# A change to a kernel

A Trainium2 kernel in Tile. Each change is traced through the code before it is run; then its result is given, and at the end why.

## The inputs

From the reference program:

~~~python
D_MODEL = 1024
BATCH = 1
SEQ = 512
DEPTH = 2
HEAD_DIM = 64
N_HEADS = D_MODEL // HEAD_DIM
SB_HEADS = N_HEADS // 2
NSA_HEADS = N_HEADS - SB_HEADS
NSA_KV_GROUPS = 2
FOX_HEADS = N_HEADS
CMP_LEN = 32
CMP_STRIDE = 16
SEL_LEN = 64
SEL_TOP = 16
WINDOW = 512
N_BRANCH = 3
Q_BLOCK = 128
ROPE_THETA = 500000.0
ROT_DIM = HEAD_DIM // 4
D_FF = 256 * ((8 * D_MODEL // 3 + 255) // 256)
CONV_WIDTH = 3
NORM_EPS = 1e-6
N_EVEN = (DEPTH + 1) // 2
N_ODD = DEPTH // 2
SB_W = SB_HEADS * HEAD_DIM
NSA_QW = NSA_HEADS * HEAD_DIM
NSA_KVW = NSA_KV_GROUPS * HEAD_DIM
EVEN_SPLITS = (SB_W, SB_W, SB_W, NSA_QW) + (NSA_KVW,) * 6 + (NSA_HEADS * N_BRANCH,)
EVEN_IN = sum(EVEN_SPLITS)
FOX_W = FOX_HEADS * HEAD_DIM
ODD_SPLITS = (FOX_W, FOX_W, FOX_W, FOX_HEADS)
ODD_IN = sum(ODD_SPLITS)
kernel_name = 'hybrid_stickbreak_nsa_fox_convffn'
_drawn_inputs = setup_inputs
def setup_inputs(seed: int = 0) -> dict:
    key = jax.random.key(seed)
    k = jax.random.split(key, 17)
    def nrm(kk, shape, scale):
        return jax.random.normal(kk, shape, jnp.float32) * scale
    d = D_MODEL
    lc = CMP_LEN * HEAD_DIM
    return {
        'x': nrm(k[0], (BATCH, SEQ, d), 1.0),
        'attn_norm': 1.0 + nrm(k[1], (DEPTH, d), 0.02),
        'ffn_norm': 1.0 + nrm(k[2], (DEPTH, d), 0.02),
        'ev_w_in': nrm(k[3], (N_EVEN, d, EVEN_IN), d ** -0.5),
        'ev_cmp_pos_k': nrm(k[4], (N_EVEN, CMP_LEN, HEAD_DIM), 0.2),
        'ev_cmp_pos_v': nrm(k[5], (N_EVEN, CMP_LEN, HEAD_DIM), 0.2),
        'ev_cmp_w_k': nrm(k[6], (N_EVEN, lc, HEAD_DIM), lc ** -0.5),
        'ev_cmp_w_v': nrm(k[7], (N_EVEN, lc, HEAD_DIM), lc ** -0.5),
        'ev_w_out': nrm(k[8], (N_EVEN, SB_W + NSA_QW, d), (SB_W + NSA_QW) ** -0.5),
        'od_w_in': nrm(k[9], (N_ODD, d, ODD_IN), d ** -0.5),
        'od_b_f': 2.0 + nrm(k[10], (N_ODD, FOX_HEADS), 0.5),
        'od_w_out': nrm(k[11], (N_ODD, FOX_W, d), FOX_W ** -0.5),
        'ffn_w_in': nrm(k[12], (DEPTH, d, 2 * D_FF), d ** -0.5),
        'ffn_conv_w': nrm(k[13], (DEPTH, CONV_WIDTH, D_FF), CONV_WIDTH ** -0.5),
        'ffn_conv_b': nrm(k[14], (DEPTH, D_FF), 0.02),
        'ffn_w_out': nrm(k[15], (DEPTH, D_FF, d), D_FF ** -0.5),
        'final_norm': 1.0 + nrm(k[16], (d,), 0.02),
    }
def setup_inputs(seed=0):
    import zlib
    import numpy as np
    out = dict(_drawn_inputs(seed))
    spreads = {}
    factors = {'attn_norm': 3.165,
     'ffn_norm': 2.782,
     'ev_cmp_pos_k': 8.0,
     'ffn_conv_b': 4.187,
     'final_norm': 2.864}
    for name, (base, spread) in spreads.items():
        noise = np.random.default_rng([zlib.crc32(name.encode()), seed]).standard_normal(out[name].shape)
        drawn = base * np.exp(spread * noise) if base else spread * noise
        out[name] = jnp.asarray(drawn.astype(out[name].dtype))
    for name, factor in factors.items():
        out[name] = (out[name] * factor).astype(out[name].dtype)
    return out
~~~

## The kernel

This version passes the check below. Parts that the changes do not touch are left out, as marked.

~~~python
import math
from contextlib import ExitStack
import numpy as np
import concourse.bass as bass
import concourse.tile as tile
from concourse import mybir
from concourse._compat import with_exitstack
F32 = mybir.dt.float32
F32R = mybir.dt.float32r
BF = mybir.dt.bfloat16
AF = mybir.ActivationFunctionType
ALU = mybir.AluOpType
AX = mybir.AxisListType
PSUM = bass.MemoryType.PSUM
P = 128
SEQ = 512
D = 1024
NK = D // P
NF = 22
NB = SEQ // P
NEG = -1.0e30
EPS = 1e-6
POFF = {0: 0, 1: 512, 3: 896, 2: 1024}
EOFF = [0, 128, 384, 768]
# ... lines 25 to 43 stand in the diff
    pe, act, dve, pool, sp = nc.tensor, nc.scalar, nc.vector, nc.gpsimd, nc.sync
    EP = ctx.enter_context
    cp = EP(tc.tile_pool(name="cp", bufs=1))
    xp = EP(tc.tile_pool(name="xp", bufs=1))
    wp = EP(tc.tile_pool(name="wp", bufs=2))
    pp = EP(tc.tile_pool(name="pp", bufs=2, space=PSUM))
    def mm(out, l, r, st, sp_):
        pe.matmul(out, l, r, start=st, stop=sp_)
    def table(last=None):
        if last is None:
            return act.preload_act_table_set("natural_log_exp_and_others").ins
        with tc.issue_after(last):
# ... lines 56 to 58 left out
    X = [xp.tile([P, SEQ], F32, name=f"x{c}") for c in range(NK)]
    XH = [xp.tile([P, SEQ], F32R, name=f"xh{c}") for c in range(NK)]
    XL = [xp.tile([P, SEQ], F32R, name=f"xl{c}") for c in range(NK)]
    ng = cp.tile([P, 5, NK], F32, name="ng")
    sp.dma_start(ng, A["ng"])
    for c in range(NK):
        sp.dma_start(X[c], A["x"][c])
    ident = cp.tile([P, P], F32, name="ident")
    identb = cp.tile([P, P], BF, name="identb")
    trib = cp.tile([P, P], BF, name="trib")
    mk = cp.tile([P, SEQ], F32, name="mk")
    ones = cp.tile([P, P], F32, name="ones")
    sp.dma_start(ident, A["ident"])
    sp.dma_start(mk, A["mk"])
    tri32 = wp.tile([P, P], F32, tag="tri32", bufs=1, name="tri32")
    sp.dma_start(tri32, A["tri"])
    sp.dma_start(ones, A["ones"])
    pool.tensor_copy(identb, ident)
    pool.tensor_copy(trib, tri32)
    conv = cp.tile([P, 2, NF, 4], F32, name="conv")
    sp.dma_start(conv, A["conv"])
    rstd = cp.tile([P, SEQ], F32, name="rstd")
    rtok = cp.tile([P, NB], F32, name="rtok")
    acc = cp.tile([P, SEQ], F32, name="acc")
    def weights(src, shape):
        w = wp.tile(shape, F32, tag="wraw", bufs=3, name="wraw")
        sp.dma_start(w, src)
        h = wp.tile(shape, F32R, tag="whi", bufs=2, name="whi")
        l = wp.tile(shape, F32R, tag="wlo", bufs=2, name="wlo")
        act.copy(h, w)
        dve.tensor_sub(l, w, h.bitcast(F32))
# ... lines 90 to 120 stand in the diff
        if c == 0:
            pool.tensor_copy(acc, sq)
        else:
            pool.tensor_add(acc, acc, sq)
        if not (final or hold):
            scale_x(c, layer)
    def scale_x(c, layer):
        g = ng[:, layer, c:c + 1]
        act.activation(XH[c], X[c], AF.Copy, scale=g)
        dve.scalar_tensor_tensor(XL[c], X[c], g, XH[c].bitcast(F32), op0=ALU.mult, op1=ALU.subtract)
    def feed_late(m, layer):
        feed(m, layer, hold=m >= NK - 2)
        if m == NK - 1:
            scale_x(NK - 2, layer)
            scale_x(NK - 1, layer)
    def inv_sqrt(r, ss, n):
        t = wp.tile([P, SEQ], F32, tag="sq", bufs=2, name="rs_t")
        u = wp.tile([P, SEQ], F32, tag="sq", bufs=2, name="rs_u")
        t, u = t[:, :n], u[:, :n]
        dve.tensor_scalar(t, ss, 1.0 / D, EPS, op0=ALU.mult, op1=ALU.add)
        act.activation(u, t, AF.Ln)
        act.activation(r, u, AF.Exp, scale=-0.5)
        dve.tensor_mul(u, r, r)
# ... lines 144 to 154 stand in the diff
    for c in range(NK):
        feed(c, 0)
    def split_q(qp, qf, name, rows=(0, 64)):
        qh = qp.tile([P, SEQ], F32R, tag="st_h", bufs=1, name="st_h")
        ql = qp.tile([P, SEQ], F32R, tag="st_l", bufs=1, name="st_l")
        act.copy(qh, qf)
        dve.tensor_sub(ql, qf, qh.bitcast(F32))
        q = qp.tile([P, 2, SEQ], F32R, tag="q2", bufs=2, name=name)
        for hd in range(2):
            for d0, s in ((rows[hd], qh), (64 - rows[hd], ql)):
                sp.dma_start(q[d0:d0 + 64, hd].bitcast(F32), s[hd * 64:hd * 64 + 64].bitcast(F32))
        return q
    def split_k(qp, kf, tag, bufs):
        kh = qp.tile([P, SEQ], F32R, tag="st_h", bufs=1, name="st_h")
        kl = qp.tile([P, SEQ], F32R, tag=tag + "l", bufs=bufs, name=tag + "l")
        act.copy(kh, kf)
        dve.tensor_sub(kl, kf, kh.bitcast(F32))
        k2 = qp.tile([P, 2, SEQ], F32R, tag=tag, bufs=bufs, name=tag)
        for hd in range(2):
            for d0 in (0, 64):
                sp.dma_start(k2[d0:d0 + 64, hd].bitcast(F32), kh[hd * 64:hd * 64 + 64].bitcast(F32))
        return k2, kl
    def evac(qp, ps, scale):
        f = qp.tile([P, SEQ], F32, tag="qf", bufs=2, name="qf")
        if scale == 1.0:
            dve.tensor_mul(f, ps, rstd)
        else:
            dve.scalar_tensor_tensor(f, ps, scale, rstd, op0=ALU.mult, op1=ALU.mult)
        return f
    def put_v(vt, h0, nh, tb, ps, c0):
        src = ps[:, c0:c0 + nh * 64].rearrange("p (h d) -> p h d", d=64)
        r = rtok[:, tb:tb + 1]
        act.activation(vt[:, h0:h0 + nh, tb, 0:64], src, AF.Copy, scale=r)
        dve.scalar_tensor_tensor(vt[:, h0:h0 + nh, tb, 64:128], src, r,
                                 vt[:, h0:h0 + nh, tb, 0:64].bitcast(F32),
                                 op0=ALU.mult, op1=ALU.subtract)
    def scores(ps, i, q, hd, k2, kl, kd, more=None):
        w = P * (i + 1)
        t = slice(i * P, i * P + P)
        r0 = 64 * kd
        mm(ps[:, 0:w], q[:, hd, t], k2[:, kd, 0:w], True, False)
# ... lines 196 to 218 stand in the diff
        act.copy(tmp[a:a + 64], o[b:b + 64])
        dve.tensor_add(of[a:a + 64], o[a:a + 64], tmp[a:a + 64])
# ... lines 221 to 286 stand in the diff
            ap = es.enter_context(tc.tile_pool(name="ap0", bufs=2))
            c0 = es.enter_context(tc.tile_pool(name="c0", bufs=1))
            rc = c0.tile([P, SEQ], F32, name="rc")
            rs = c0.tile([P, SEQ], F32, name="rs")
            sp.dma_start(rc, A["ropec"])
            sp.dma_start(rs, A["ropes"])
            OH = [c0.tile([P, SEQ], F32R, name=f"oh{c}") for c in range(NK - 2)] + XH[NK - 2:]
            OL = [c0.tile([P, SEQ], F32R, name=f"ol{c}") for c in range(NK - 2)] + XL[NK - 2:]
            gates = c0.tile([P, NB, 24], F32, name="gates")
            gate = c0.tile([P, 3, 8, NB], F32, name="gate")
            Q, K, VT = {}, {}, {}
            def rope(f):
                s = ap.tile([P, SEQ], F32, tag="lt", bufs=2, name="swp")
# ... lines 300 to 303 left out
                u = ap.tile([P, SEQ], F32, tag="lt", bufs=2, name="rp")
# ... lines 305 to 307 left out
            def q_use(key, rp):
                def use(ps):
                    f = evac(qp, ps, 0.125)
                    if rp:
                        rope(f)
                    Q[key] = (split_q(qp, f, "q2", (64 * (key[1] // 2),) * 2 if rp else (0, 64)), f)
                return use
            def k_use(key, rp, tag, bufs):
                def use(ps):
                    f = evac(qp, ps, 1.0)
                    if rp:
                        rope(f)
                    K[key] = split_k(qp, f, tag, bufs)
                return use
            def v_use(key, nh):
                vt = ap.tile([P, nh, NB, P], F32R, tag="vt", bufs=2, name="vt")
                VT[key] = vt
                def use(tb, ps):
                    put_v(vt, 0, nh, tb, ps, 0)
                    if key == "n":
                        act.activation(gates[:, tb], ps[:, 256:280], AF.Exp, scale=nrt[:, tb:tb + 1])
                return use
            U = A["wu0"]
# ... lines 331 to 354 stand in the diff
                    f = evac(qp, ps, 1.0)
                    t2 = ap.tile([P, 2, SEQ], F32, tag="e", bufs=2, name="t2")
                    for g in range(2):
                        sp.dma_start(t2[0:64, g], f[g * 64:g * 64 + 64])
                        sp.dma_start(t2[64:128, g, 0:SEQ - 1], f[g * 64:g * 64 + 64, 1:SEQ])
                    pt = c0.tile([P, 16], F32, name="pos" + key)
                    sp.dma_start(pt, A["pos" + key])
                    wc = ap.tile([P, 16, 64], F32, tag="ph", bufs=2, name="wc")
                    sp.dma_start(wc, A["wc" + key])
                    gt = ap.tile([P, 16, 2, 31], F32, tag="pl", bufs=2, name="gt")
                    for g in range(2):
                        for half in range(2):
                            v = t2[:, g, half * 16:half * 16 + 496]
# ... lines 368 to 374 stand in the diff
                            mm(ps2[0:64, 0:62], wc[:, lp], gg, lp == 0, lp == 15)
                        else:
                            mm(ps2[0:62, 0:64], gg, wc[:, lp], lp == 0, lp == 15)
                    if key == "k":
                        kc = c0.tile([64, 2, 31], F32, name="kc")
                        dve.tensor_copy(kc.rearrange("p g c -> p (g c)"), ps2[0:64, 0:62])
# ... lines 381 to 386 left out
                        sp.dma_start(tab, A["ctab"])
# ... lines 388 to 390 left out
                        bd = c0.tile([P, 2, 2, 32], F32, name="bd")
                        pool.memset(bd, 0.0)
                        for g in range(2):
                            for hh in range(2):
                                sp.dma_start(bd[hh * 64:hh * 64 + 64, g, hh, 0:31], kc[:, g])
                        T2["bd"] = bd
                    else:
                        vc = c0.tile([64, 64], F32, name="vc")
                        dve.tensor_copy(vc[0:62], ps2[0:62, 0:64])
                        vz = c0.tile([64, 2, 2, P], F32, name="vz")
                        pool.memset(vz, 0.0)
                        for g in range(2):
                            for hh in range(2):
                                sp.dma_start(vz[hh * 32:hh * 32 + 31, g, hh, 0:64], vc[g * 31:g * 31 + 31])
                        T2["vz"] = vz
                return use
            def make_gates():
                g = gates.rearrange("p t c -> p (t c)")
                dve.tensor_scalar(g, g, 1.0, None, op0=ALU.add)
                dve.reciprocal(g, g)
                dve.tensor_copy(gate.rearrange("p b h t -> p t h b"),
                                gates.rearrange("p t (h b) -> p t h b", b=3))
            cm = c0.tile([P, NB, 32], F32, name="cm")
# ... lines 414 to 481 stand in the diff
                    cw = conv[:, layer, c]
                    a = fp.tile([P, SEQ], F32, tag="a", bufs=2, name="a")
                    t = fp.tile([P, SEQ], F32, tag="tt", bufs=2, name="tt")
                    b = fp.tile([P, SEQ], F32, tag="b", bufs=2, name="b")
                    def use_a(ps):
                        dve.tensor_mul(a, ps, rstd)
                        act.activation(t, a, AF.Identity, bias=cw[:, 3:4], scale=cw[:, 2:3])
                        dve.scalar_tensor_tensor(t[:, 2:], a[:, :SEQ - 2], cw[:, 0:1], t[:, 2:], op0=ALU.mult, op1=ALU.add)
                        dve.scalar_tensor_tensor(t[:, 1:], a[:, :SEQ - 1], cw[:, 1:2], t[:, 1:], op0=ALU.mult, op1=ALU.add)
                        silu.append(act.activation(t, t, AF.Silu).ins)
                    def use_b(ps):
                        dve.tensor_mul(b, ps, rstd)
                        dve.tensor_mul(b, b, t)
                        gh = fp.tile([P, SEQ], F32R, tag="gh", bufs=14, name="gh")
                        gl = fp.tile([P, SEQ], F32R, tag="gl", bufs=14, name="gl")
                        act.copy(gh, b)
# ... lines 498 to 512 stand in the diff
            qp = es.enter_context(tc.tile_pool(name="qp1", bufs=2))
            ap = es.enter_context(tc.tile_pool(name="ap1", bufs=2))
            c1 = es.enter_context(tc.tile_pool(name="c1", bufs=1))
            OH = [c1.tile([P, SEQ], F32R, name=f"oh{c}") for c in range(NK - 2)] + XH[NK - 2:]
            OL = [c1.tile([P, SEQ], F32R, name=f"ol{c}") for c in range(NK - 2)] + XL[NK - 2:]
            bf = c1.tile([P, 16], F32, name="bf")
            sp.dma_start(bf, A["bf"])
            sel32 = c1.tile([P, 16], F32, name="sel32")
            sp.dma_start(sel32, A["sel"])
            sel = c1.tile([P, 16, P], F32R, name="sel")
            pool.tensor_copy(sel, sel32.unsqueeze(2).to_broadcast([P, 16, P]))
            lf = c1.tile([P, NB, P], F32, name="lf")
            pool.memset(lf, 0.0)
            ch = c1.tile([P, SEQ], F32R, name="ch")
            uo = c1.tile([P, SEQ], F32, name="uo")
            sp.dma_start(uo, A["uo"])
            Q, K, VT = {}, {}, {}
            U = A["wu1"]
            def q_use(key):
                def use(ps):
                    Q[key] = split_q(qp, evac(qp, ps, 0.125), "q2")
                return use
            def k_use(key):
                def use(ps):
                    K[key] = split_k(qp, evac(qp, ps, 1.0), "k2", 2)
                return use
            def v_use(g):
                vt = ap.tile([P, 4, NB, P], F32R, tag="vt", bufs=2, name="vt")
                VT[g] = vt
                def use(tb, ps):
                    if g == 0:
                        y = c1.tile([P, 16], F32, name="fy")
                        ab = c1.tile([P, 16], F32, name="fab")
                        dve.scalar_tensor_tensor(y, ps[:, 256:272], rtok[:, tb:tb + 1], bf, op0=ALU.mult, op1=ALU.add)
                        act.activation(ab, y, AF.Abs)
                        act.activation(ab, ab, AF.Exp, scale=-1.0)
                        act.activation(ab, ab, AF.Ln, bias=1.0)
                        dve.tensor_scalar(y, y, 0.0, None, op0=ALU.min)
                        dve.tensor_sub(lf[:, tb, 0:16], y, ab)
                        dve.tensor_copy(lf[:, tb, 32:48], lf[:, tb, 0:16])
                    put_v(vt, 0, 4, tb, ps, 0)
                return use
            def wv(g):
# ... lines 556 to 596 stand in the diff
    for c in range(NK):
        dve.scalar_tensor_tensor(X[c], X[c], ng[:, 4, c:c + 1], rstd, op0=ALU.mult, op1=ALU.mult)
        sp.dma_start(A["out"][c], X[c])
def _units(w):
# ... lines 601 to 605 left out
def _consts():
    f = np.float32
    inv = (f(500000.0) ** (-(np.arange(8, dtype=f) * f(2.0) / f(16)))).astype(f)
    def rope(pos):
        ang = (pos.astype(f)[:, None] * inv[None, :]).astype(f)
        c, s = np.cos(ang).astype(f), np.sin(ang).astype(f)
        C = np.ones((64, len(pos)), f)
        S = np.zeros((64, len(pos)), f)
        C[0:8], C[8:16] = c.T, c.T
        S[0:8], S[8:16] = -s.T, s.T
        return C, S
    C, S = rope(np.arange(SEQ))
# ... lines 618 to 622 left out
    sel = np.zeros((P, 16), f)
    sel[np.arange(16), np.arange(16)] = -1.0
    sel[np.arange(16) + 32, np.arange(16)] = -1.0
    return dict(
        ident=np.eye(P, dtype=f),
        tri=np.where(q[None, :] < q[:, None], 0.0, NEG).astype(f),
        mk=np.concatenate([np.zeros((P, 384), f), np.where(q[None, :] <= q[:, None], 0.0, NEG).astype(f)], 1),
# ... lines 630 to 635 left out
def layout(inp):
# ... lines 637 to 643 left out
    sq, sk, sv, nq, kc, vc, ksl, vsl, kwn, vwn, g = [w[:, o[n]:o[n + 1]] for n in range(11)]
# ... lines 645 to 648 left out
    for n, key in (("k", "ev_cmp_pos_k"), ("v", "ev_cmp_pos_v")):
# ... lines 650 to 666 left out
def kernel(**inputs):
# ... lines 668 to 671 left out
    A = {n: nc.dram_tensor(n, a.shape, mybir.dt.from_np(a.dtype), kind="ExternalInput").ap() for n, a in arrays.items()}
    A["out"] = nc.dram_tensor("out", (NK, P, SEQ), F32, kind="ExternalOutput").ap()
# ... lines 674 to 677 left out
~~~

## The check

Each version is built for the chip and then run in the instruction-level simulator with its race detector on. The run must end, and the outputs must be finite and agree with the reference within bounds. A version can fail by a data race, a semaphore race, a deadlock, NaN or inf, wrong values, a read of memory that it has not written, or a refusal by the build. The simulator fills memory that was never written with NaN and refuses most reads of bytes that still belong to an earlier tile. Tile gives a tile its slot at its first write; tiles of one tag take their slots in the order in which the code first writes them, while other ready work may be reordered; a deadlock over slots is found when the kernel is built. The race detector takes semaphore waits and drains, with what follows from them, as order. Queue order serves between TensorE's matmuls and transposes, except in the row-tile case below; on another engine it does not order a compute instruction's write after an earlier compute instruction's read, whatever the distance. It also counts as data races, when nothing orders them, two engines on one PSUM bank and 32-partition quadrant, reads included; two matmuls from different row tiles of one tiling mode into one bank and quadrant; and two Pool instructions in which different Q7 cores both read or both write the same 16 partitions, the cores being counted from each operand's start partition. A wait on an engine's compute instruction covers its earlier compute instructions. Most reads of SBUF or PSUM bytes last written under another tensor's name are refused, padding included.

## Change 1, to the kernel above

~~~diff
--- before.py
+++ after.py
@@ -25,19 +25,50 @@
 G0 = [0, 256, 512]
 L0V = [256, 256, 280]
 L1V = [272, 256, 256, 256]
-def drive(*gens):
-    items = [[g, n, 0] for g, n in gens]
-    while items:
-        items.sort(key=lambda t: t[2] / t[1])
-        it = items[0]
-        try:
-            next(it[0])
-            it[2] += 1
-        except StopIteration:
-            items.remove(it)
-def chain(*gs):
-    for g in gs:
-        yield from g
+class Fill:
+    def __init__(self):
+        self.q = []
+    def add(self, *gens):
+        self.q.extend([g, False] for g in gens)
+    def _start(self, n):
+        for it in self.q[:n]:
+            if not it[1]:
+                it[1] = True
+                next(it[0])
+    def step(self, n):
+        while n > 0 and self.q:
+            self._start(2)
+            try:
+                next(self.q[0][0])
+                n -= 1
+            except StopIteration:
+                self.q.pop(0)
+    def all(self):
+        while self.q:
+            self.step(1)
+def pipeline(heads, fill, steps):
+    prev = None
+    for n, h in enumerate(list(heads) + [None]):
+        seq = []
+        for i in range(NB):
+            if h is not None:
+                seq.append(lambda i=i: h.S(i))
+            if prev is not None and i < 3:
+                seq.append(lambda i=i: prev.T(i))
+        if h is not None:
+            seq.append(h.N)
+        if prev is not None:
+            seq.append(lambda: prev.V(0))
+            seq.append(lambda: prev.V(1))
+            seq.append(prev.O)
+        f = steps(n)
+        done = 0
+        for m, a in enumerate(seq):
+            a()
+            want = f * (m + 1) // len(seq)
+            fill.step(want - done)
+            done = want
+        prev = h
 @with_exitstack
 def trunk(ctx, tc, A):
     nc = tc.nc
@@ -90,31 +121,31 @@
         return h, l
     def unit(src, use):
         h, l = weights(src, [P, NK, P])
-        ps = pp.tile([P, SEQ], F32, tag="mm", bufs=3, name="mm")
         yield
+        ps = pp.tile([P, SEQ], F32, tag="mm", bufs=2, name="mm")
         for k in range(NK):
             mm(ps, h[:, k], XH[k], k == 0, False)
             mm(ps, l[:, k], XH[k], False, False)
             mm(ps, h[:, k], XL[k], False, k == NK - 1)
+            if k == NK - 1:
+                use(ps)
             yield
-        use(ps)
-        yield
     def vgroup(srcs, n, use):
         ws = [weights(s, [P, NK // 2, n]) for s in srcs]
         yield
         for tb in range(NB):
             t = slice(tb * P, tb * P + P)
-            ps = pp.tile([P, SEQ], F32, tag="mm", bufs=3, name="mm")
+            ps = pp.tile([P, SEQ], F32, tag="mm", bufs=2, name="mm")
             for k in range(NK):
                 h, l = ws[k // 4]
                 o = ps[:, 0:n]
                 mm(o, XH[k][:, t], h[:, k % 4], k == 0, False)
                 mm(o, XH[k][:, t], l[:, k % 4], False, False)
                 mm(o, XL[k][:, t], h[:, k % 4], False, k == NK - 1)
-                if k % 4 == 3:
+                if k == NK - 1:
+                    use(tb, ps)
+                if k % 2 == 1:
                     yield
-            use(tb, ps)
-            yield
     def feed(c, layer, final=False, hold=False):
         sq = wp.tile([P, SEQ], F32, tag="sq", bufs=2, name="sq")
         act.activation(sq, X[c], AF.Square)
@@ -144,11 +175,11 @@
         dve.scalar_tensor_tensor(u, t, -0.5, u, op0=ALU.mult, op1=ALU.mult)
         dve.scalar_tensor_tensor(r, u, 1.5, r, op0=ALU.add, op1=ALU.mult)
     def norm_stats(tok):
-        ps = pp.tile([P, SEQ], F32, tag="mm", bufs=3, name="mm")
+        ps = pp.tile([P, SEQ], F32, tag="mm", bufs=2, name="mm")
         mm(ps, ones, acc, True, True)
         inv_sqrt(rstd, ps, SEQ)
         if tok:
-            ps2 = pp.tile([P, SEQ], F32, tag="mm", bufs=3, name="mm")
+            ps2 = pp.tile([P, SEQ], F32, tag="mm", bufs=2, name="mm")
             for tb in range(NB):
                 mm(ps2[:, tb:tb + 1], acc[:, tb * P:tb * P + P], ones[:, 0:1], True, True)
             inv_sqrt(rtok, ps2[:, :NB], NB)
@@ -196,23 +227,83 @@
         mm(ps[:, 0:w], q[r0:r0 + 64, hd, t], kl[r0:r0 + 64, 0:w], False, more is None)
         if more is not None:
             more(ps, w, i)
-    def pv(ap, e, vt, vh, o, first, last):
-        ph = ap.tile([P, 1280], F32R, tag="ph", bufs=2, name="ph")
-        pl = ap.tile([P, 1280], F32R, tag="pl", bufs=2, name="pl")
-        for grp, (g0, g1) in (((0,), (0, 512)), ((1, 3), (512, 1024)), ((2,), (1024, 1280))):
+    class Head:
+        def __init__(self, ap, q, hd, k, kd, vt, vh, get_o, first, last, more=None, gate=None, done=None):
+            self.__dict__.update(locals())
+            self.started = False
+        def start(self):
+            if self.started:
+                return
+            self.started = True
+            for n in ("q", "k", "vt", "gate"):
+                v = getattr(self, n)
+                if callable(v):
+                    setattr(self, n, v())
+            self.e = self.ap.tile([P, 1280], F32, tag="e", bufs=2, name="e")
+            self.nm = self.ap.tile([P, NB], F32, tag="nm", bufs=2, name="nm")
+            self.dn = self.ap.tile([P, NB], F32, tag="dn", bufs=2, name="dn")
+        def S(self, i):
+            self.start()
+            w = P * (i + 1)
+            ps = pp.tile([P, SEQ], F32, tag="s", bufs=3, name="s")
+            scores(ps, i, self.q, self.hd, *self.k, self.kd, self.more)
+            ei = self.e[:, EOFF[i]:EOFF[i] + w]
+            nm, dn = self.nm[:, i:i + 1], self.dn[:, i:i + 1]
+            dve.tensor_tensor_reduce(ei, ps[:, 0:w], mk[:, 384 - P * i:512], scale=-1.0, scalar=3.0e38,
+                                     op0=ALU.add, op1=ALU.min, accum_out=nm)
+            act.activation(ei, ei, AF.Exp, bias=nm, scale=-1.0, accum_out=dn)
+        def N(self):
+            dve.reciprocal(self.dn, self.dn)
+            if self.gate is not None:
+                dve.tensor_mul(self.dn, self.dn, self.gate)
+            for i in range(NB):
+                ei = self.e[:, EOFF[i]:EOFF[i] + P * (i + 1)]
+                pool.tensor_scalar(ei, ei, self.dn[:, i:i + 1], 1.0, op0=ALU.mult, op1=ALU.mult)
+        def T(self, n):
+            if n == 0:
+                self.ph = self.ap.tile([P, 1280], F32R, tag="ph", bufs=2, name="ph")
+                self.pl = self.ap.tile([P, 1280], F32R, tag="pl", bufs=2, name="pl")
+            grp, (g0, g1) = (((0,), (0, 512)), ((1, 3), (512, 1024)), ((2,), (1024, 1280)))[n]
             ps = pp.tile([P, SEQ], F32, tag="t", bufs=2, name="t")
             for j in grp:
                 for i in range(j, NB):
                     o0 = POFF[j] - g0 + (i - j) * P
-                    pe.transpose(ps[:, o0:o0 + P], e[:, EOFF[i] + j * P:EOFF[i] + j * P + P], ident)
-            act.copy(ph[:, g0:g1], ps[:, 0:g1 - g0])
-            dve.tensor_sub(pl[:, g0:g1], ps[:, 0:g1 - g0], ph[:, g0:g1].bitcast(F32))
-            yield
-        for n, j in enumerate((0, 1, 3, 2)):
-            w = SEQ - j * P
-            mm(o[:, j * P:SEQ], vt[:, vh, j], ph[:, POFF[j]:POFF[j] + w], first and n == 0, False)
-            mm(o[:, j * P:SEQ], vt[:, vh, j], pl[:, POFF[j]:POFF[j] + w], False, last and n == 3)
-            yield
+                    pe.transpose(ps[:, o0:o0 + P], self.e[:, EOFF[i] + j * P:EOFF[i] + j * P + P], ident)
+            ph, pl = self.ph[:, g0:g1], self.pl[:, g0:g1]
+            act.copy(ph, ps[:, 0:g1 - g0])
+            dve.tensor_sub(pl, ps[:, 0:g1 - g0], ph.bitcast(F32))
+        def V(self, n):
+            if n == 0:
+                self.o = self.get_o()
+            for j in ((0, 1), (3, 2))[n]:
+                w = SEQ - j * P
+                o, v = self.o[:, j * P:SEQ], self.vt[:, self.vh, j]
+                mm(o, v, self.ph[:, POFF[j]:POFF[j] + w], self.first and j == 0, False)
+                mm(o, v, self.pl[:, POFF[j]:POFF[j] + w], False, self.last and j == 2)
+        def O(self):
+            if self.done is not None:
+                self.done(self.o)
+    class SbHead(Head):
+        def S(self, i):
+            self.start()
+            w = P * (i + 1)
+            ps = pp.tile([P, SEQ], F32, tag="s", bufs=3, name="s")
+            def more(ps, w, i):
+                mm(ps[:, i * P:w], identb, trib, False, True)
+            scores(ps, i, self.q, self.hd, *self.k, self.kd, more)
+            z = ps[:, 0:w]
+            ei = self.e[:, EOFF[i]:EOFF[i] + w]
+            lt = self.ap.tile([P, SEQ], F32, tag="lt", bufs=2, name="lt")
+            l = lt[:, 0:w]
+            act.activation(l, z, AF.Abs)
+            act.activation(l, l, AF.Exp, scale=-1.0)
+            act.activation(l, l, AF.Ln, bias=1.0)
+            dve.scalar_tensor_tensor(l, z, 0.0, l, op0=ALU.max, op1=ALU.add)
+            dve.tensor_tensor_scan(ei[:, ::-1], l[:, ::-1], l[:, ::-1], 0.0, op0=ALU.add, op1=ALU.bypass)
+            dve.tensor_sub(ei, z, ei)
+            act.activation(ei, ei, AF.Exp)
+        def N(self):
+            pass
     def out_head(ap, o, hd, of):
         a, b = (0, 64) if hd == 0 else (64, 0)
         tmp = wp.tile([P, SEQ], F32, tag="sq", bufs=2, name="otmp")
@@ -221,66 +312,23 @@
     def out_pair(of, oh, ol, c):
         act.copy(oh[c], of)
         dve.tensor_sub(ol[c], of, oh[c].bitcast(F32))
-    def softmax_head(ap, q, hd, k2, kl, vt, vh, o, first, last, kd, more=None, gate=None):
-        e = ap.tile([P, 1280], F32, tag="e", bufs=2, name="e")
-        nm = ap.tile([P, NB], F32, tag="nm", bufs=2, name="nm")
-        dn = ap.tile([P, NB], F32, tag="dn", bufs=2, name="dn")
-        for i in range(NB):
-            w = P * (i + 1)
-            ps = pp.tile([P, SEQ], F32, tag="s", bufs=2, name="s")
-            scores(ps, i, q, hd, k2, kl, kd, more)
-            ei = e[:, EOFF[i]:EOFF[i] + w]
-            dve.tensor_tensor_reduce(ei, ps[:, 0:w], mk[:, 384 - P * i:512], scale=-1.0, scalar=3.0e38,
-                                     op0=ALU.add, op1=ALU.min, accum_out=nm[:, i:i + 1])
-            act.activation(ei, ei, AF.Exp, bias=nm[:, i:i + 1], scale=-1.0, accum_out=dn[:, i:i + 1])
-            yield
-        dve.reciprocal(dn, dn)
-        if gate is not None:
-            dve.tensor_mul(dn, dn, gate)
-        for i in range(NB):
-            ei = e[:, EOFF[i]:EOFF[i] + P * (i + 1)]
-            pool.tensor_scalar(ei, ei, dn[:, i:i + 1], 1.0, op0=ALU.mult, op1=ALU.mult)
+    def proj(m, srcs, oh, ol, use=None):
+        n = len(oh)
+        ws = [(weights(src, [P, kn, P]), kn) for src, kn in srcs]
         yield
-        yield from pv(ap, e, vt, vh, o, first, last)
-    def sb_head(ap, q, hd, k2, kl, vt, vh, o):
-        e = ap.tile([P, 1280], F32, tag="e", bufs=2, name="e")
-        for i in range(NB):
-            w = P * (i + 1)
-            ps = pp.tile([P, SEQ], F32, tag="s", bufs=2, name="s")
-            def more(ps, w, i):
-                mm(ps[:, i * P:w], identb, trib, False, True)
-            scores(ps, i, q, hd, k2, kl, hd, more=more)
-            z = ps[:, 0:w]
-            ei = e[:, EOFF[i]:EOFF[i] + w]
-            lt = ap.tile([P, SEQ], F32, tag="lt", bufs=2, name="lt")
-            l = lt[:, 0:w]
-            act.activation(l, z, AF.Abs)
-            act.activation(l, l, AF.Exp, scale=-1.0)
-            act.activation(l, l, AF.Ln, bias=1.0)
-            dve.scalar_tensor_tensor(l, z, 0.0, l, op0=ALU.max, op1=ALU.add)
-            dve.tensor_tensor_scan(ei[:, ::-1], l[:, ::-1], l[:, ::-1], 0.0, op0=ALU.add, op1=ALU.bypass)
-            dve.tensor_sub(ei, z, ei)
-            act.activation(ei, ei, AF.Exp)
-            yield
-        yield
-        yield from pv(ap, e, vt, vh, o, True, True)
-    def proj_out(srcs, oh, ol, nl, use=None):
-        n = len(oh)
-        for m in range(NK):
-            ps = pp.tile([P, SEQ], F32, tag="mm", bufs=3, name="mm")
-            k = 0
-            for (src, kn) in srcs(m):
-                h, l = weights(src, [P, kn, P])
-                for kk in range(kn):
-                    mm(ps, h[:, kk], oh[k], k == 0, False)
-                    mm(ps, l[:, kk], oh[k], False, False)
-                    mm(ps, h[:, kk], ol[k], False, k == n - 1)
-                    k += 1
-                    yield
-            dve.tensor_add(X[m], X[m], ps)
-            if use is not None:
-                use(m)
-            yield
+        ps = pp.tile([P, SEQ], F32, tag="mm", bufs=2, name="mm")
+        k = 0
+        for (h, l), kn in ws:
+            for kk in range(kn):
+                mm(ps, h[:, kk], oh[k], k == 0, False)
+                mm(ps, l[:, kk], oh[k], False, False)
+                mm(ps, h[:, kk], ol[k], False, k == n - 1)
+                k += 1
+                if k == n:
+                    dve.tensor_add(X[m], X[m], ps)
+                    if use is not None:
+                        use(m)
+                yield
     def layer0():
         with ExitStack() as es:
             qp = es.enter_context(tc.tile_pool(name="qp0", bufs=2))
@@ -331,24 +379,26 @@
             def wv(g):
                 a = A[f"wv0_{g}"]
                 return [a[0], a[1]]
-            def sb_pair(p):
-                of = ap.tile([P, SEQ], F32, tag="of", bufs=1, name="of")
-                for hd in range(2):
-                    h = 2 * p + hd
-                    o = pp.tile([P, SEQ], F32, tag="o", bufs=1, name="o")
-                    yield from sb_head(ap, Q[p][0], hd, *K[p], VT[h // 4], h % 4, o)
-                    out_head(ap, o, hd, of)
-                    yield
-                out_pair(of, OH, OL, p)
+            OF = {}
+            def new_o():
+                o = pp.tile([P, SEQ], F32, tag="o", bufs=1, name="o")
+                return o
+            def head_done(c, hd):
+                def done(o):
+                    if hd == 0:
+                        OF[c] = ap.tile([P, SEQ], F32, tag="of", bufs=1, name="of")
+                    out_head(ap, o, hd, OF[c])
+                    if hd == 1:
+                        out_pair(OF[c], OH, OL, c)
+                return done
             nrt = c0.tile([P, NB], F32, name="nrt")
-            gq = unit(U[0], q_use(0, False))
-            next(gq)
+            fl = Fill()
+            fl.add(unit(U[0], q_use(0, False)))
+            fl._start(1)
             norm_stats(True)
             dve.tensor_scalar(nrt, rtok, -1.0, None, op0=ALU.mult)
-            for _ in gq:
-                pass
-            drive((unit(U[4], k_use(0, False, "k2", 2)), 10))
-            drive((vgroup(wv(0), 256, v_use(0, 4)), 13))
+            fl.add(unit(U[4], k_use(0, False, "k2", 2)), vgroup(wv(0), 256, v_use(0, 4)))
+            fl.all()
             T2 = {}
             def c_use(key):
                 def use(ps):
@@ -368,7 +418,7 @@
                             v = v.rearrange("p (c r two) -> p r c two", r=8, two=2)[:, :, :, 0]
                             b = pt[:, half * 8:half * 8 + 8].unsqueeze(2).to_broadcast([P, 8, 31])
                             dve.tensor_add(gt[:, half * 8:half * 8 + 8, g], v, b)
-                    ps2 = pp.tile([P, SEQ], F32, tag="s", bufs=2, name="s")
+                    ps2 = pp.tile([P, SEQ], F32, tag="s", bufs=3, name="s")
                     for lp in range(16):
                         gg = gt[:, lp].rearrange("p g c -> p (g c)")
                         if key == "k":
@@ -414,68 +464,89 @@
             cv = c0.tile([P, NB], F32, name="cv")
             sp.dma_start(cm, A["cmask"])
             sp.dma_start(cv, A["cvalid"])
-            def cmp_pair(p):
+            class CmpHead:
+                def __init__(self, p):
+                    self.p = p
+                def S(self, i):
+                    if i:
+                        return
+                    p = self.p
+                    qf = Q["n", p][1]
+                    ps = pp.tile([P, SEQ], F32, tag="s", bufs=3, name="s")
+                    bd = T2["bd"][:, p // 2].rearrange("p h c -> p (h c)")
+                    for i in range(NB):
+                        mm(ps[:, i * 64:i * 64 + 64], qf[:, i * P:i * P + P], bd, True, True)
+                    s = ap.tile([P, NB, 2, 32], F32, tag="cs", bufs=1, name="cs")
+                    m = ap.tile([P, NB, 2], F32, tag="cmx", bufs=1, name="cmx")
+                    z = ps[:, 0:256].rearrange("p (t h c) -> p t h c", h=2, c=32)
+                    dve.tensor_tensor(s, z, cm.unsqueeze(2).to_broadcast([P, NB, 2, 32]), op=ALU.add)
+                    dve.tensor_reduce(m, s, axis=AX.X, op=ALU.max)
+                    dve.tensor_tensor(s, s, m.unsqueeze(3).to_broadcast([P, NB, 2, 32]), op=ALU.subtract)
+                    act.activation(s, s, AF.Exp)
+                    dve.tensor_reduce(m, s, axis=AX.X, op=ALU.add)
+                    dve.reciprocal(m, m)
+                    dve.tensor_mul(m, m, cv.unsqueeze(2).to_broadcast([P, NB, 2]))
+                    dve.tensor_mul(m, m, gate[:, 0, 2 * p:2 * p + 2].rearrange("p h t -> p t h"))
+                    dve.tensor_tensor(s, s, m.unsqueeze(3).to_broadcast([P, NB, 2, 32]), op=ALU.mult)
+                    self.s = s
+                def T(self, n):
+                    if n < 2:
+                        return
+                    pt = pp.tile([P, SEQ], F32, tag="t", bufs=2, name="t")
+                    for i in range(NB):
+                        pe.transpose(pt[0:64, i * P:i * P + P], self.s[:, i].rearrange("p h c -> p (h c)"), ident)
+                    pc = ap.tile([64, SEQ], F32, tag="pc", bufs=1, name="pc")
+                    act.copy(pc, pt[0:64])
+                    T2["pc"] = pc
+                def N(self):
+                    pass
+                def V(self, n):
+                    pass
+                def O(self):
+                    pass
+            def nsa_heads(p):
+                yield CmpHead(p)
                 g = p // 2
-                qf = Q["n", p][1]
-                ps = pp.tile([P, SEQ], F32, tag="s", bufs=2, name="s")
-                bd = T2["bd"][:, g].rearrange("p h c -> p (h c)")
-                for i in range(NB):
-                    mm(ps[:, i * 64:i * 64 + 64], qf[:, i * P:i * P + P], bd, True, True)
-                s = ap.tile([P, NB, 2, 32], F32, tag="cs", bufs=1, name="cs")
-                m = ap.tile([P, NB, 2], F32, tag="cmx", bufs=1, name="cmx")
-                z = ps[:, 0:256].rearrange("p (t h c) -> p t h c", h=2, c=32)
-                dve.tensor_tensor(s, z, cm.unsqueeze(2).to_broadcast([P, NB, 2, 32]), op=ALU.add)
-                dve.tensor_reduce(m, s, axis=AX.X, op=ALU.max)
-                dve.tensor_tensor(s, s, m.unsqueeze(3).to_broadcast([P, NB, 2, 32]), op=ALU.subtract)
-                act.activation(s, s, AF.Exp)
-                dve.tensor_reduce(m, s, axis=AX.X, op=ALU.add)
-                dve.reciprocal(m, m)
-                dve.tensor_mul(m, m, cv.unsqueeze(2).to_broadcast([P, NB, 2]))
-                dve.tensor_mul(m, m, gate[:, 0, 2 * p:2 * p + 2].rearrange("p h t -> p t h"))
-                dve.tensor_tensor(s, s, m.unsqueeze(3).to_broadcast([P, NB, 2, 32]), op=ALU.mult)
-                yield
-                pt = pp.tile([P, SEQ], F32, tag="t", bufs=2, name="t")
-                for i in range(NB):
-                    pe.transpose(pt[0:64, i * P:i * P + P], s[:, i].rearrange("p h c -> p (h c)"), ident)
-                pc = ap.tile([64, SEQ], F32, tag="lt", bufs=2, name="pc")
-                act.copy(pc, pt[0:64])
-                T2["pc"] = pc
-                yield
-            def nsa_pair(p):
-                yield from cmp_pair(p)
-                pc = T2["pc"]
-                g = p // 2
-                of = ap.tile([P, SEQ], F32, tag="of", bufs=1, name="of")
                 for hd in range(2):
+                    box = []
+                    def first_o(hd=hd, box=box):
+                        o = new_o()
+                        mm(o, T2["vz"][:, g, hd], T2["pc"], True, False)
+                        box.append(o)
+                        return o
                     h = 2 * p + hd
-                    o = pp.tile([P, SEQ], F32, tag="o", bufs=1, name="o")
-                    mm(o, T2["vz"][:, g, hd], pc, True, False)
                     for b, key in ((1, "s"), (2, "w")):
-                        yield from nsa_branch(p, g, hd, h, b, key, o)
-                    out_head(ap, o, hd, of)
-                    yield
-                out_pair(of, OH, OL, 4 + p)
-            def nsa_branch(p, g, hd, h, b, key, o):
-                k2, kl2 = K[key]
-                yield from softmax_head(ap, Q["n", p][0], hd, k2, kl2, VT["n"], 2 * (b - 1) + g, o, False, b == 2,
-                                        g, gate=gate[:, b, h])
-            drive((sb_pair(0), 26), (chain(unit(U[1], q_use(1, False)), unit(U[5], k_use(1, False, "k2", 2))), 20))
-            drive((sb_pair(1), 26), (chain(unit(U[2], q_use(2, False)), unit(U[6], k_use(2, False, "k2", 2)),
-                                           vgroup(wv(1), 256, v_use(1, 4))), 33))
-            drive((sb_pair(2), 26), (chain(unit(U[3], q_use(3, False)), unit(U[7], k_use(3, False, "k2", 2)),
-                                           unit(U[12], c_use("k")), unit(U[13], c_use("v"))), 40))
-            drive((sb_pair(3), 26), (chain(vgroup(wv(2), 280, v_use("n", 4)), unit(U[14], k_use("s", True, "k2", 2)),
-                                           unit(U[15], k_use("w", True, "k2", 2)), unit(U[8], q_use(("n", 0), True))), 43))
+                        yield Head(ap, lambda: Q["n", p][0], hd, lambda key=key: K[key], g, lambda: VT["n"],
+                                   2 * (b - 1) + g, first_o if b == 1 else (lambda box=box: box[0]), False, b == 2,
+                                   gate=gate[:, b, h], done=head_done(4 + p, hd) if b == 2 else None)
+            fl.add(unit(U[1], q_use(1, False)), unit(U[5], k_use(1, False, "k2", 2)),
+                   unit(U[2], q_use(2, False)), unit(U[6], k_use(2, False, "k2", 2)),
+                   vgroup(wv(1), 256, v_use(1, 4)),
+                   unit(U[3], q_use(3, False)), unit(U[7], k_use(3, False, "k2", 2)),
+                   unit(U[12], c_use("k")), unit(U[13], c_use("v")),
+                   vgroup(wv(2), 280, v_use("n", 4)),
+                   unit(U[14], k_use("s", True, "k2", 2)), unit(U[15], k_use("w", True, "k2", 2)),
+                   unit(U[8], q_use(("n", 0), True)))
+            heads = [SbHead(ap, lambda p=p: Q[p][0], hd, lambda p=p: K[p], hd,
+                            lambda p=p: VT[p // 2], (2 * p + hd) % 4, new_o, True, True, done=head_done(p, hd))
+                     for p in range(4) for hd in range(2)]
+            pipeline(heads, fl, lambda n: 15)
+            fl.all()
             make_gates()
-            for p in range(4):
-                nxt = [(unit(U[9 + p], q_use(("n", p + 1), True)), 10)] if p < 3 else []
-                drive((nsa_pair(p), 52), *nxt)
-            drive((proj_out(lambda m: [(A["wo0"][m], NK)], OH, OL, 1, lambda m: feed_late(m, 1)), 80))
+            part = lambda m: proj(m, [(A["wo0"][m][:, 0:4], 4)], OH[:4], OL[:4])
+            nq = lambda p: unit(U[8 + p], q_use(("n", p), True))
+            fl.add(nq(1), part(0), part(1), nq(2), part(2), part(3), nq(3), part(4), part(5), part(6), part(7))
+            heads = [h for p in range(4) for h in nsa_heads(p)]
+            pipeline(heads, fl, lambda n: 3)
+            fl.all()
+            fl.add(*[proj(m, [(A["wo0"][m][:, 4:8], 4)], OH[4:], OL[4:], lambda m: feed_late(m, 1)) for m in range(NK)])
+            fl.all()
     layer0()
     def ffn(layer, nl, final):
         norm_stats(False)
         with ExitStack() as es:
             fp = es.enter_context(tc.tile_pool(name=f"fp{layer}", bufs=2))
+            fl = Fill()
             for half in range(2):
                 GH, GL = [], []
                 for c in range(11 * half, 11 * half + 11):
@@ -498,15 +569,15 @@
                         dve.tensor_sub(gl, b, gh.bitcast(F32))
                         GH.append(gh)
                         GL.append(gl)
-                    for _ in unit(A["wfi"][layer, 2 * c], use_a):
-                        pass
-                    for _ in unit(A["wfi"][layer, 2 * c + 1], use_b):
-                        pass
+                    fl.add(unit(A["wfi"][layer, 2 * c], use_a), unit(A["wfi"][layer, 2 * c + 1], use_b))
+                    fl.step(8 if c == 11 * half else 16)
+                fl.all()
                 if half:
                     table(silu[-1])
                 src = lambda m: [(A["wfo6"][layer, m, half], 6), (A["wfo5"][layer, m, half], 5)]
                 use = (lambda m: feed(m, nl, final)) if half else None
-                drive((proj_out(src, GH, GL, nl, use), 1))
+                fl.add(*[proj(m, src(m), GH, GL, use) for m in range(NK)])
+                fl.all()
     ffn(0, 2, False)
     def layer1():
         with ExitStack() as es:
@@ -556,41 +627,50 @@
                 a = A[f"wv1_{g}"]
                 return [a[0], a[1]]
             def cums():
-                ps = pp.tile([P, SEQ], F32, tag="s", bufs=2, name="s")
+                ps = pp.tile([P, SEQ], F32, tag="s", bufs=3, name="s")
                 for tb in range(NB):
                     mm(ps[:, tb * P:SEQ], lf[:, tb], uo[:, 0:SEQ - tb * P], tb == 0, tb == NB - 1)
                 act.copy(ch, ps)
                 dve.tensor_sub(ch[32:48], ps[32:48], ch[32:48].bitcast(F32))
-            gq = unit(U[0], q_use(0))
-            next(gq)
+            fl = Fill()
+            fl.add(unit(U[0], q_use(0)))
+            fl._start(1)
             norm_stats(True)
-            for _ in gq:
-                pass
-            drive((unit(U[8], k_use(0)), 10))
-            drive((vgroup(wv(0), 272, v_use(0)), 13))
+            fl.add(unit(U[8], k_use(0)), vgroup(wv(0), 272, v_use(0)))
+            fl.all()
             cums()
-            def fox_pair(p):
-                of = ap.tile([P, SEQ], F32, tag="of", bufs=1, name="of")
-                for hd in range(2):
-                    h = 2 * p + hd
-                    o = pp.tile([P, SEQ], F32, tag="o", bufs=1, name="o")
-                    def more(ps, w, i):
-                        mm(ps[:, 0:w], sel[:, h], ch[:, 0:w], False, True)
-                    yield from softmax_head(ap, Q[p], hd, *K[p], VT[h // 4], h % 4, o, True, True, hd, more=more)
-                    out_head(ap, o, hd, of)
-                    yield
-                out_pair(of, OH, OL, p)
-            for p in range(8):
-                nxt = []
-                if p < 7:
-                    gs = [unit(U[p + 1], q_use(p + 1)), unit(U[9 + p], k_use(p + 1))]
-                    n = 20
-                    if p % 2 == 1:
-                        gs.append(vgroup(wv(p // 2 + 1), 256, v_use(p // 2 + 1)))
-                        n += 13
-                    nxt = [(chain(*gs), n)]
-                drive((fox_pair(p), 28), *nxt)
-            drive((proj_out(lambda m: [(A["wo1"][m], NK)], OH, OL, 3, lambda m: feed_late(m, 3)), 80))
+            OF = {}
+            def new_o():
+                o = pp.tile([P, SEQ], F32, tag="o", bufs=1, name="o")
+                return o
+            def head_done(c, hd):
+                def done(o):
+                    if hd == 0:
+                        OF[c] = ap.tile([P, SEQ], F32, tag="of", bufs=1, name="of")
+                    out_head(ap, o, hd, OF[c])
+                    if hd == 1:
+                        out_pair(OF[c], OH, OL, c)
+                return done
+            def cum_pass(h):
+                def more(ps, w, i):
+                    mm(ps[:, 0:w], sel[:, h], ch[:, 0:w], False, True)
+                return more
+            part = lambda m: proj(m, [(A["wo1"][m][:, 0:4], 4)], OH[:4], OL[:4])
+            for p in range(1, 8):
+                fl.add(unit(U[p], q_use(p)), unit(U[8 + p], k_use(p)))
+                if p % 2 == 1 and p < 7:
+                    g = p // 2 + 1
+                    fl.add(vgroup(wv(g), 256, v_use(g)))
+                if p == 6:
+                    fl.add(part(0), part(1))
+            fl.add(*[part(m) for m in range(2, NK)])
+            heads = [Head(ap, lambda p=p: Q[p], hd, lambda p=p: K[p], hd, lambda p=p: VT[p // 2], (2 * p + hd) % 4,
+                          new_o, True, True, more=cum_pass(2 * p + hd), done=head_done(p, hd))
+                     for p in range(8) for hd in range(2)]
+            pipeline(heads, fl, lambda n: 12)
+            fl.all()
+            fl.add(*[proj(m, [(A["wo1"][m][:, 4:8], 4)], OH[4:], OL[4:], lambda m: feed_late(m, 3)) for m in range(NK)])
+            fl.all()
     layer1()
     ffn(1, 4, True)
     norm_stats(False)
~~~

### Trace

1. The diff, hunk by hunk.
- Top: `drive`/`chain` become `Fill` (a queue of generators, the first two started) and `pipeline` (S of one head, T/V/O of the previous one).
- `unit`, `vgroup`, `norm_stats`: PSUM tag "mm" goes from 3 to 2 buffers; `use` now runs in the k == 7 step.
- `Head`/`SbHead` replace the head generators; PSUM tag "s" goes from 2 to 3. Tags e, nm, dn, ph, pl and lt keep two buffers.
- `proj` replaces `proj_out`: one generator per m, all weights requested at its start.
- Layer 0: `OF`, `new_o`, `head_done`, `CmpHead` (tag "pc", one buffer, formerly "lt"), `nsa_heads`; the output projection is split in two.
- `ffn`: units go to `fl` and are advanced by 8 or 16 steps per c.
- Layer 1: the same pipeline with 12 steps a round; split projection.

2. PSUM. Before: mm 3 + s 2 + t 2 + o 1 = 8. After: mm 2 + s 3 + t 2 + o 1 = 8. Each [P, 512] fp32 tile is 2 KiB, one bank; the Trainium skill's PSUM page gives 8 banks per partition. It fits.

3. Step counts. A started `unit` costs 8 steps, with `use(ps)` in the eighth. `vgroup` costs 4 × 4 = 16, and a half `proj` costs 4. StopIteration costs nothing, since `n -= 1` follows only a successful `next`.

4. Layer 0 stick-breaking, 15 steps a round. Ends: Q1 8, K1 16, Q2 24, K2 32, V1 48, Q3 56, K3 64, c_k 72, c_v 80, V"n" 96, K"s" 104, K"w" 112, Q n0 120. The `pipeline` rounds for p begin after 30p steps: K1 16 ≤ 30, V1 48 ≤ 60, K3 64 ≤ 90. Each dictionary entry exists before its lambda is called.

5. Do the two slots of "q2" or "k2" close a cycle? A full round has 11 actions, with wants 1, 2, 4, 5, 6, 8, 9, 10, 12, 13, 15. Q2 ends at local step 9 of round 1, after action 7, S(3), so the readers of Q0 are already traced. K"w" ends at local step 7 of round 7, after action 6, while head 7's S(3) is action 7 and still reads K[3]. The first writes of K"w" therefore wait for matmuls traced later. Those matmuls need only Q[3], K[3] and an "s" bank, whose older users do not depend on K"w". `rope` takes its "lt" tiles before `split_k` and frees them without the k2 slot. Ready work may pass, so this stalls and makes no cycle.

6. NSA, 3 steps a round, five heads per p. nq(1) ends at 8, nq(2) at 24, nq(3) at 40; rounds 5, 10 and 15 begin after 15, 30 and 45. OH[6] is XH[6]; it is written by head 14's O in round 15, after nq(3) has read XH[6]. OH[0..3] were filled by the stick-breaking heads. `first_o` writes "o" with start True from `T2["pc"]`, which `CmpHead.T(2)` wrote one round before; the "w" branch uses `box[0]`, filled in the preceding round's V(0). This closes.

7. Layer 1, 12 steps a round. V1 ends at 32, K2 48, K3 64, V2 80, K4 96, K5 112, V3 128, K6 144, part(0) and part(1) 152, Q7 160, K7 168. p=7 starts in round 14 after 168 steps, just in time. OH[6] is written in round 14 by head 13, after K7's last read of XH[6]. VT[2] starts near step 68 in round 5, with the heads of VT[0] finished in round 4. This closes.

8. `proj` requests two weights each in `ffn`, and two are started: four whi tiles over two slots. The third waits for matmuls of the first `proj`, which need only the first two. No cycle.

9. `ffn`: which tiles do the deferred callbacks see? The body of the c loop binds `cw`, `a`, `t` and `b` as locals of `ffn`, and defines `use_a(ps)` and `use_b(ps)` over them with no default arguments. A Python closure looks a variable up when called, so all these functions share one cell per name. The old code drained each unit before the next c.

10. By hand, half 0. At c = 0, a0, t0, b0 are bound; the units for a and b are added; `fl.step(8)` runs exactly the 8 steps of the first. `use_a` writes a0 and t0 correctly. The second unit is started only: its weights are loaded, no matmul yet.

11. At c = 1, `t = fp.tile(..., tag="tt", bufs=2)` rebinds the cell to t1, and likewise a1, b1, cw. Then `fl.step(16)` runs the pending second unit of c = 0 first. Its eighth step calls c = 0's `use_b`, which issues `dve.tensor_mul(b, ps, rstd)` into b1 and `dve.tensor_mul(b, b, t)` with t = t1.

12. Has anything written t1 by then? Its first writer is `act.activation(t, a, AF.Identity, ...)` in c = 1's `use_a`, reached in the other 8 steps of this `fl.step(16)`. The multiply is traced first, so no dependency can put that write ahead of it. t1 has no contents under its name at this read. Could the wanted data be there by chance? No: t0, which holds the SiLU result, is a separate tile.

13. Middle and last trips. At c = 5, `use_b` of c = 4 reads t5 before its write, so the fault repeats. At c = 10, the `use_b` of c = 9 reads t10; then `fl.all()` runs the last `use_b` with t10 still bound, which is right. Ten of eleven channels per half pair wrongly. Even if the bytes were readable, the gate would be wrong. `GH` is appended in channel order, so only the operands are at fault.

14. Weighing. The layer 0 and layer 1 schedules close; the K"w" slot only stalls. The certain fault on every schedule is the late-bound `t` in `use_b`, met first in `ffn(0, 2, False)` at c = 1: a read of a tile before its first write. The bytes are either never-written NaN or an earlier tile's, which the check refuses. NaN surfacing or wrong values would be later consequences of the same read. The forecast is an unwritten or stale read.

Verdict before the run: it reads memory that it has not written, or goes out of bounds (chance of passing: 3 in 100).

### Result

The version read memory that it had not written, or went out of bounds.

~~~text
RuntimeError: Attempt to read data for sbuf tensor tt_3564 (id: 464) accessed memory that's potentially conflicting with
  - st_l_2825 (line 190, id: 374)
~~~

## Trying a fix

Steps 11 and 12 found it. `tt_3564` is the late-bound `t`, not yet written when a deferred `use_b` reads it; `st_l_2825` at line 190 is the `ql` tile of `split_q`, whose bytes lie there. Each callback must bind its own tiles; `use_a` gets the same.

~~~diff
--- before.py
+++ after.py
@@ -555,5 +555,5 @@
                     t = fp.tile([P, SEQ], F32, tag="tt", bufs=2, name="tt")
                     b = fp.tile([P, SEQ], F32, tag="b", bufs=2, name="b")
-                    def use_a(ps):
+                    def use_a(ps, cw=cw, a=a, t=t):
                         dve.tensor_mul(a, ps, rstd)
                         act.activation(t, a, AF.Identity, bias=cw[:, 3:4], scale=cw[:, 2:3])
@@ -561,5 +561,5 @@
                         dve.scalar_tensor_tensor(t[:, 1:], a[:, :SEQ - 1], cw[:, 1:2], t[:, 1:], op0=ALU.mult, op1=ALU.add)
                         silu.append(act.activation(t, t, AF.Silu).ins)
-                    def use_b(ps):
+                    def use_b(ps, b=b, t=t):
                         dve.tensor_mul(b, ps, rstd)
                         dve.tensor_mul(b, b, t)
~~~

The defaults freeze `t` and `b` at definition, so channel c multiplies by its own SiLU result, written by `use_a` of c eight steps earlier. Calls still pass only `ps`. At most two `tt` tiles are live, which matches two buffers, and no space is added. Layer 1 has not yet been simulated by the stopped run; recounted, its K and V entries arrive just in time, so a hidden fault there is the remaining, small risk. Chance of passing: 90 in 100.

The patched version passed the check.

The pass confirms that binding the tiles at definition cures the fault, here in the simulator and not on a chip, and the check met no second fault. It gives up no overlap. The `use_a` defaults alter nothing under these step counts and were not tested alone. "K and V entries arrive just in time" is wrong for V: `VT[g] = vt` runs when `fl.add` is called. K1, K3 and K5 also have slack, ending at 16, 64 and 112 against 24, 72 and 120.

## Why change 1 failed

The deciding rules are Python's late binding, seen in the code, and the check's refusal of bytes last written under another name. The earlier kernel had the same closures, but drained each unit before the next c, so every callback ran while its own tiles were bound. A chip would be harmed (not run): the code multiplies by the wrong tile for ten of eleven channels per half.

The trace in hindsight. The forecast was right, by the cause that the message supports and the passing run bears out. Steps 9 to 12 decided it, and they hold. Step 6 is exact only for hd 0 where it says that `T2["pc"]` was written "one round before": for hd 1, `first_o` runs three rounds after `CmpHead.T(2)`, which is still in order. Recounted and right: eight banks, unit ends at 112 and 120 in layer 0 and at 168 in layer 1, and ten of eleven channels per half. The message settles the doubt in step 14, "either never-written NaN or an earlier tile's": it was an earlier tile's. The stall of K"w" in step 5 was never called a fault. Its schedule is unchanged in the patched version, so it does no harm to the check.

To carry over. When callbacks that were drained within a loop pass are queued past it, check every loop variable and tile name that they close over. Each one that is rebound before the callback runs must be bound per pass, or the callback uses a later pass's value, which here is a tile before its first write.
